# A change to a kernel

A Trainium2 kernel in raw Bass. Each change is traced through the code before it is run; then its result is given, and at the end why.

## The inputs

From the reference program:

~~~python
D_MODEL = 1024
BATCH = 1
SEQ = 256
DEPTH = 2
GRID_W = 64
CTX_LEN = 256
HEAD_DIM = 64
ROPE_BASE = 10000.0
NORM_EPS = 1e-6
NEG_INF = -1e30
Q_BLOCK = 128
DIFF_HEADS = 4
DIFF_WIDTH = DIFF_HEADS * 2 * HEAD_DIM
NA_HEADS = 8
NA_WIDTH = NA_HEADS * HEAD_DIM
NA_MAX_ROWS = 8
NA_COLS = 16
AB_Q_COLS = DIFF_WIDTH + NA_WIDTH
AB_IN = 3 * DIFF_WIDTH + 3 * NA_WIDTH
AB_OUT = DIFF_WIDTH + NA_WIDTH
GQA_HEADS = 16
GQA_KV_HEADS = 4
GQA_GROUP = GQA_HEADS // GQA_KV_HEADS
SWA_WINDOW = 128
C_Q_COLS = GQA_HEADS * HEAD_DIM
C_KV_COLS = GQA_KV_HEADS * HEAD_DIM
C_IN = C_Q_COLS + 2 * C_KV_COLS
FFN_HIDDEN = (8 * D_MODEL + 3 * 256 - 1) // (3 * 256) * 256
N_EVEN = (DEPTH + 1) // 2
N_ODD = DEPTH // 2
DEPTH_2 = 4
N_MIXERS = 3
MEM_LEN = 256
BLOCK = 128
ROPE_THETA = 10000.0
NEG = -1e30
LN_EPS = 1e-5
RMS_EPS = 1e-6
A_HEADS = 16
A_KV_HEADS = 4
A_HEAD_DIM = 64
A_WINDOW = 128
LRU_WIDTH = D_MODEL
LRU_BLOCKS = 4
LRU_BLOCK_W = LRU_WIDTH // LRU_BLOCKS
LRU_CONV = 4
LRU_C = 8.0
def setup_inputs(seed=0):
    out = dict(first_inputs(seed))
    for name, value in second_inputs(seed + 1).items():
        if name != "x":
            out[name + "_2"] = value
    return out
def setup_inputs(seed=0):
    import zlib
    import numpy as np
    out = dict(_drawn_inputs(seed))
    spreads = {}
    factors = {'norm_g': 8.0,
     'diff_lambda': 8.0,
     'diff_sub_g': 8.0,
     'na_rpb': 8.0,
     'attn_sinks': 8.0,
     'final_g': 5.481,
     'a_sinks_2': 7.629,
     'b_conv_b_2': 8.0,
     'b_b_rgate_2': 38.513,
     'b_b_igate_2': 8.0,
     'c_q_norm_2': 8.0,
     'c_kv_norm_2': 8.0,
     'f_conv_b_2': 8.0}
    for name, (base, spread) in spreads.items():
        noise = np.random.default_rng([zlib.crc32(name.encode()), seed]).standard_normal(out[name].shape)
        drawn = base * np.exp(spread * noise) if base else spread * noise
        out[name] = jnp.asarray(drawn.astype(out[name].dtype))
    for name, factor in factors.items():
        out[name] = (out[name] * factor).astype(out[name].dtype)
    return out
~~~

## The kernel

This version passes the check below. Parts that the changes do not touch are left out, as marked.

~~~python
import math
from contextlib import ExitStack
import numpy as np
import concourse.bass as bass
from concourse import mybir
P = 128
T = 256
D = 1024
# ... lines 9 to 15 stand in the diff
N_COND = P + 4 * (KD - 1)
EPS_RMS = 1e-6
EPS_LN = 1e-5
FAR = 1e30
HD = 64
ALPHA = (2.0 * 4) ** 0.25
LAM_INIT = 0.8 - 0.6 * math.exp(-0.3 * 0)
LAYERS2 = 4
QR, KVR = 384, 256
def head_order(kv_heads, group):
    order = []
    for pair in range(kv_heads // 2):
        for g in range(group):
            order += [2 * pair * group + g, (2 * pair + 1) * group + g]
    return order
ORDER = head_order(4, 4)
AXIAL = np.concatenate([np.arange(0, 16), np.arange(32, 48), np.arange(16, 32), np.arange(48, 64)])
PLAIN = np.arange(64)
def head_columns(heads, within, base=0):
    return np.concatenate([base + 64 * h + within for h in heads])
def column_layout():
    sizes = [
        ("cond", 2 * KD), ("ada_b", 2 * 48), ("norm_g", 2 * 2 * KD), ("final_g", KD),
        ("ln_g", 4 * 3 * KD), ("ln_b", 4 * 3 * KD), ("conv_w", 4 * KD), ("conv_b", KD),
        ("rgate_b", KD), ("igate_b", KD), ("lru_lambda", KD), ("q_norm", QR // P), ("kv_norm", KVR // P),
        ("f_conv_w", 4 * 3 * 2 * FT), ("f_conv_b", 4 * 2 * FT), ("sub_g", 1),
        ("diff_lambda", 4 * HD), ("sinks_c", 16), ("sinks_a", 2 * 16),
    ]
    at, n = {}, 0
    for name, size in sizes:
        at[name] = n
        n += size
    return at, n
CONSTS = {"cos_ax": 0, "sin_ax": 256, "cos": 512, "sin": 768, "swap": 1024, "ident": 1152,
          "swa": 1280, "causal": 1536, "band1": 2048, "na": 2560}
N_CONSTS = 2560 + 384
def constants():
    out = np.zeros((P, N_CONSTS), np.float32)
    t = np.arange(T)
    inv = (10000.0 ** (-np.arange(16, dtype=np.float32) / 16)).astype(np.float32)
    row, col = (t // 64).astype(np.float32), (t % 64).astype(np.float32)
    half = np.concatenate([inv[:, None] * row, inv[:, None] * col])
    inv2 = (1.0 / (10000.0 ** (np.arange(0, 64, 2, dtype=np.float32) / 64))).astype(np.float32)
    plain = inv2[:, None] * t.astype(np.float32)
    for name, ang in (("_ax", half), ("", plain)):
        c, s = np.cos(ang).astype(np.float32), np.sin(ang).astype(np.float32)
        out[:, CONSTS["cos" + name]:][:, :T] = np.concatenate([c, c, c, c])
        out[:, CONSTS["sin" + name]:][:, :T] = np.concatenate([-s, s, -s, s])
    p = np.arange(P)
    swap = np.zeros((P, P), np.float32)
    swap[p ^ 32, p] = 1.0
    out[:, CONSTS["swap"]:][:, :P] = swap
    out[:, CONSTS["ident"]:][:, :P] = np.eye(P, dtype=np.float32)
    q, k = p[:, None], p[None, :]
    tri = np.where(k <= q, 0.0, FAR)
    zero = np.zeros((P, P))
    out[:, CONSTS["swa"]:][:, :T] = np.concatenate([np.where(k > q, 0.0, FAR), tri], 1)
    out[:, CONSTS["causal"]:][:, :2 * T] = np.concatenate([zero, tri, zero, zero], 1)
    out[:, CONSTS["band1"]:][:, :2 * T] = np.concatenate([np.where(k >= q, 0.0, FAR), zero, zero, zero], 1)
    qc, kc = p[:, None] % 64, np.arange(384)[None, :] % 64
    start = np.clip(qc - 8, 0, 48)
    out[:, CONSTS["na"]:][:, :384] = np.where((kc >= start) & (kc < start + 16), 0.0, FAR)
    return out
def unit_bases():
    stages = [("ada0a", 16), ("ab", 32 - 8), ("ada0b", 48), ("ab_out", 8), ("ffn_x0", 66), ("ffn_c0", 66),
              ("c_in", 12), ("ada1", 32), ("c_out", 8), ("ffn_x1", 66), ("mem", 16)]
    for l in range(LAYERS2):
        kind = l % 3
        stages += [[(f"a{l}", 12), (f"a{l}_out", 8)],
                   [(f"b{l}_u", 8), (f"b{l}_gate", 2), (f"b{l}_gates", 4), (f"b{l}_gate2", 6), (f"b{l}_out", 8)],
                   [(f"m{l}_down", 6), (f"m{l}_uq", 6), (f"m{l}_ukv", 4), (f"m{l}_out", 8)]][kind]
        stages += [(f"x{l}_q", 8), (f"x{l}_out", 8), (f"f{l}", 66)]
    stages += [("spare", 3)]
    at, n = {}, 0
    for name, size in stages:
        at[name] = n
        n += size
    return at, n
UNITS, N_UNITS = unit_bases()
COLS, N_COLS = column_layout()
class Ledger:
    def __init__(self):
        self.at = {}
    def begin(self, semaphores):
        self.semaphores = semaphores
        self.name_of = {id(s): n for n, s in semaphores.items()}
        self.count = {n: 0 for n in semaphores}
    def mark(self, semaphore, *event):
        name = self.name_of[id(semaphore)]
        self.count[name] += 1
        self.at[event] = (name, self.count[name])
        return semaphore, 1
    def when(self, *event):
        if event not in self.at:
            if self.final:
                raise KeyError(event)
            return next(iter(self.semaphores.values())), 1
        name, value = self.at[event]
        return self.semaphores[name], value
def write_program(nc, ins, out, ledger):
    fp32 = mybir.dt.float32
    fp32r = mybir.dt.float32r
    ALU = mybir.AluOpType
    ACT = mybir.ActivationFunctionType
    AX = mybir.AxisListType
    mark, when = ledger.mark, ledger.when
    with ExitStack() as ctx:
        def sb(name, cols, dt=fp32):
            return ctx.enter_context(nc.sbuf_tensor(name, [P, cols], dt))
        xt = sb("xt", 8 * 2 * T)
        high = sb("high", 8 * 2 * T, fp32r)
        low = sb("low", 8 * 2 * T, fp32r)
        qt = sb("qt", 8 * 2 * T)
        kt = sb("kt", 8 * 2 * T)
# ... lines 130 to 138 stand in the diff
        consts = sb("consts", N_CONSTS)
        mods = sb("mods", 2 * 96)
        gains = sb("gains", 2 * 2 * 2 * KD)
        cond = sb("cond_silu", 2 * KD)
        cond4 = sb("cond4", N_COND, fp32r)
        ada_rows = sb("ada_rows", 512)
        ada_cols = sb("ada_cols", 16)
        small = sb("small", 96)
        soft = sb("soft", 112)
        neg_sinks = sb("neg_sinks", 48)
        ones = sb("ones", P)
        mean_of = sb("mean_of", P)
        rstd = sb("rstd", 2 * T)
        mu = sb("mu", T)
        var = sb("var", 2 * T)
        sums = qt[:, 0:2 * T]
        banks = [ctx.enter_context(nc.psum_tensor(f"bank{b}", [P, 512], fp32)) for b in range(8)]
        semaphores = {}
        def sem(name):
            semaphores[name] = ctx.enter_context(nc.semaphore(name))
            return semaphores[name]
        loaded = [sem(f"unit_loaded_{s}") for s in range(RING)]
        unit_high = sem("unit_high")
        unit_ready = sem("unit_ready")
        unit_used = sem("unit_used")
        columns_loaded = sem("columns_loaded")
        consts_loaded = sem("consts_loaded")
        x_loaded = sem("x_loaded")
        bias_loaded = sem("bias_loaded")
        mem_loaded = sem("mem_loaded")
        proj_ready = sem("proj_ready")
        stats_ready = sem("stats_ready")
        rot_ready = sem("rot_ready")
        scores_ready = sem("scores_ready")
        probs_t_ready = sem("probs_t_ready")
        attn_ready = sem("attn_ready")
        out_t_ready = sem("out_t_ready")
        gu_ready = sem("gu_ready")
        y_ready = sem("y_ready")
        act_done = sem("act_done")
        dve_done = sem("dve_done")
        dve_step = sem("dve_step")
        conv_base = sem("conv_base")
        conv_step = sem("conv_step")
        tanh_ready = sem("tanh_ready")
        glu_half = sem("glu_half")
        hid_value = sem("hid_value")
        hid_rounded = sem("hid_rounded")
        hid_ready = sem("hid_ready")
        stored = sem("stored")
        ledger.begin(semaphores)
        def X(k, s, n=T):
            return xt[:, 2 * T * k + T * s:2 * T * k + T * s + n]
        def hi(k, s, n=T):
            return high[:, 2 * T * k + T * s:2 * T * k + T * s + n]
# ... lines 194 to 220 left out
        def unit(u, at, n):
            a = UNIT * (u % RING) + at
            return ring_high[:, a:a + n], ring_low[:, a:a + n]
        def whole(buffer, u):
            return buffer[:, UNIT * (u % RING):UNIT * (u % RING + 1)]
# ... lines 226 to 337 left out
        def on_scalar(d, n):
            return d["nk"][1] != 512 and n % 2 == 0
        def both(base, s, a):
            at = base + 4 * (s % 4)
            return soft[:, at:at + 4].rearrange("p (i a) -> p a i", a=2)[:, a, :]
        def four(base, s, n=4):
            at = base + 4 * (s % 4)
            return soft[:, at:at + n]
        def one(base, s, a, i):
            at = base + 4 * (s % 4) + 2 * i + a
            return soft[:, at:at + 1]
        def turned(slot):
            return scr[:, 4096 + T * (slot % 4):4096 + T * (slot % 4) + T]
        def tiles_in(buffer, d):
            t, n, s = d["tiles"][0], len(d["tiles"]), d["stream"]
            return buffer[:, :].rearrange("p (k c) -> p k c", c=2 * T)[:, t:t + n, T * s:T * (s + 1)]
        def in_bank(b, n):
            return banks[b][:, 0:T * n].rearrange("p (k c) -> p k c", c=T)
        def diff_pair(n):
            return dict(tiles=[2 * (n % 2), 2 * (n % 2) + 1], stream=n // 2)
        def diff_out(h, s, i):
            return Q2(h)[:, T * s + P * i:T * s + P * (i + 1)]
        def sub_col(base, h, s, i):
            at = base + 2 * (4 * s + h) + i
            return soft[:, at:at + 1]
        def steps_at0():
            return diff_items(0) + diff_items(1) + na_items(0) + na_items(1)
        def turn_plan(items, subs):
            order = []
            for s, d in enumerate(items):
                order += [(s, n) for n in range(len(fulls(d)))]
                if s and not items[s - 1]["diff"]:
                    order.append((s - 1, "ot"))
                if s in subs:
                    order.append(("sub", subs.index(s)))
            order.append((len(items) - 1, "ot"))
            return {key: 4 + n % 2 for n, key in enumerate(order)}
        def ada_fill(plan, slot):
            if plan is None or slot not in plan["slots"]:
                return None
            n, stage = plan["slots"][slot]
            return plan["groups"][n], UNITS[plan["units"]] + 4 * n, stage
        FFNS = ["ffn_x0", "ffn_c0", "ffn_x1"] + [f"f{l}" for l in range(LAYERS2)]
        def ffn_base(name):
            return FT * FFNS.index(name)
        def conv_index(name):
            return FFNS.index(name) - 3
        with nc.Block() as block:
            @block.sync
            def _(sp):
                sp.dma_start(cols[:, :], ins["cols"]).then_inc(columns_loaded, 16)
                stream = ins["units"]
                for u in range(RING):
                    sp.dma_start(whole(ring, u), stream[u]).then_inc(loaded[u], 16)
# ... lines 392 to 402 stand in the diff
                    sp.dma_start(out[k], X(k, 0)).then_inc(stored, 16)
                sp.wait_ge(stored, 16 * KD)
            @block.tensor
            def _(pe):
                reader = {}
                state = {"owed": 0}
                def claim(b):
                    if b in reader:
                        pe.wait_ge(*when(*reader.pop(b)))
                def wait_unit(u):
                    pe.wait_ge(unit_ready, u + 1)
                def release(mm):
                    if state["owed"]:
                        mm.then_inc(unit_used, 1)
                        state["owed"] -= 1
                def product(out, w, x, start, stop, **more):
                    first = pe.matmul(out, w[0], x[0], start=start, stop=False, **more)
                    pe.matmul(out, w[0], x[1], start=False, stop=False, **more)
                    return first, pe.matmul(out, w[1], x[0], start=False, stop=stop, **more)
                def wait_high(u):
                    pe.wait_ge(unit_high, u + 1)
                def product_high(out, w, x, start):
                    first = pe.matmul(out, w[0], x[0], start=start, stop=False)
                    pe.matmul(out, w[0], x[1], start=False, stop=False)
                    return first
                def product_low(out, w, x, stop):
                    return pe.matmul(out, w[1], x[0], start=False, stop=stop)
                def project(st, u0, n_tiles, src, n, depth=KD, ready=None, base=0, per_unit=1, after=None):
                    width = P * per_unit
                    opened = 0
                    if ready and per_unit == 1:
                        opened = min(3, n_tiles)
                        for k in range(depth):
                            pe.wait_ge(*when(*ready(k)))
                            for m in range(opened):
                                if k == 0:
                                    wait_unit(u0 + m)
                                    claim(m)
                                one, mm = product(banks[m][:, 0:n], unit(u0 + m, k * width, P), src(k), k == 0,
                                                  k == depth - 1)
                                release(one)
                                if k == depth - 1:
                                    mm.then_inc(*mark(proj_ready, st, "proj", base + m))
                                    reader[m] = (st, "out", base + m)
                                    state["owed"] += 1
                        for m in range(opened if after else 0):
                            after(m)
                    for m in range(opened, n_tiles):
                        u = u0 + m // per_unit
                        if m % per_unit == 0:
                            wait_high(u)
                        b = m % 4
                        claim(b)
                        for k in range(depth):
# ... lines 457 to 471 left out
                def project_v(st, u0, n_groups, src, tok_tiles, depth=KD, width=T, units=2):
                    n = 0
                    per = depth // units
                    for j in range(n_groups):
                        u = u0 + units * j
# ... lines 477 to 682 left out
                def ffn(name, src, ready):
                    u0, base = UNITS[name], ffn_base(name)
                    assert state["owed"] == 1
                    claim(4)
                    claim(5)
                    def gate_up(r, t, halves=(0, 1)):
                        if t >= 2:
                            pe.wait_ge(hid_ready, r * BODY + (base + t - 1))
                        for half in halves:
                            u = u0 + 3 * t + half - 1
                            out = banks[4 + t % 2][:, T * half:T * (half + 1)]
                            pe.wait_ge(unit_high, r * (3 * BODY) + (u + 1))
                            for k in range(KD):
                                one = product_high(out, unit(u, k * P, P), src(k), k == 0)
                                if k == 0:
                                    one.then_inc(unit_used, 1)
                            pe.wait_ge(unit_ready, r * (3 * BODY) + (u + 1))
# ... lines 700 to 702 left out
                    def down(r, t, first=False, last=False):
                        u = u0 + 3 * t + (3 if last else 4)
                        if last:
                            u = u0 + 3 * FT - 1
                        pe.wait_ge(unit_ready, r * (3 * BODY) + (u + 1))
                        pe.wait_ge(hid_ready, r * BODY + (base + t + 1))
                        for mo in range(KD):
                            one, mm = product(banks[mo // 2][:, T * (mo % 2):T * (mo % 2) + T], unit(u, P * mo, P),
                                              hid_split(t), first and mo % 2 == 0, last, skip_group_check=True)
                            if mo == 0:
                                one.then_inc(unit_used, 1)
# ... lines 714 to 716 left out
                    for k in range(KD):
                        pe.wait_ge(*when(*ready(k)))
                        for m in range(3):
                            if k == 0:
                                wait_unit(u0 + m)
                            one, mm = product(banks[4 + m // 2][:, T * (m % 2):T * (m % 2) + T], unit(u0 + m, k * P, P),
                                              src(k), k == 0 and m != 1, k == KD - 1, skip_group_check=True)
                            if (k == 0 and m == 0) or (k == KD - 1 and m):
                                one.then_inc(unit_used, 1)
# ... lines 726 to 731 left out
                    with pe.Fori(0, (FT - 2) // BODY) as r:
                        for t in range(2, 2 + BODY):
                            gate_up(r, t)
                            down(r, t - 1)
                    down(0, FT - 1, last=True)
# ... lines 737 to 806 left out
                            for k in range(2):
                                if g == 0:
                                    pe.wait_ge(*when(st, "usplit", 2 * (m // 2) + k))
                                one, mm = product(banks[b][:, 0:T],
                                                  unit(u, 512 * (m % 4 // 2) + 256 * k + P * (m % 2), P),
                                                  split(1)(2 * (m // 2) + k), k == 0, k == 1)
                                release(one)
                            if n % 4 == 3:
                                state["owed"] += 1
                            mm.then_inc(*mark(proj_ready, st, "gate", n))
                            reader[b] = (st, "gateout", n)
                        project(st + "g2", UNITS[st + "_gate2"], 6, split(0), T)
                        attended = lambda k, st=st: (st + "y", "y", k)
                    else:
                        st = f"m{l}"
                        project(st + "d", UNITS[st + "_down"], 6, split(0), T, ready=xready)
                        stats(st + "cq", None, tiles=3)
                        rotate(st + "d", 5)
                        stats(st + "ckv", None, tiles=2)
                        project(st + "uq", UNITS[st + "_uq"], 12, split(0), T, depth=3, per_unit=2,
                                ready=lambda k: (st + "cq", "h", k),
                                after=lambda m: rotate(st + "uq", m - 1) if m > 8 else None)
                        up = lambda k: split(0)(4 + k)
                        project(st + "uk", UNITS[st + "_ukv"], 8, up, T, depth=2, per_unit=4,
                                ready=lambda k: (st + "ckv", "h", k),
                                after=lambda m: rotate(st + "uq", 11) if m == 0 else None)
                        for n in range(4):
                            t, u = n % 2, UNITS[st + "_ukv"] + 2 + n // 2
                            wait_unit(u)
                            claim(n)
                            for k in range(2):
                                one, mm = product(banks[n][:, :], tokens(0)(4 + k, t), unit(u, 512 * k, 512),
                                                  k == 0, k == 1)
                                release(one)
                            if t == 1:
                                state["owed"] += 1
                            mm.then_inc(*mark(proj_ready, st, "v", n))
                            reader[n] = (st, "vout", n)
                        needs = ([(st + "uq", "rope", 8 + m) for m in range(4)]
                                 + [(st + "d", "rope", 5), (st + "uq", "out", 7), (st + "uk", "out", 7), (st, "vout", 3)])
                        attention(st + "t", mla_items(), needs)
                        attended = lambda k, st=st: (st + "t", "o", k // 2)
                    project(st + "o", UNITS[st + "_out"], 8, split(0), T, ready=attended,
                            after=stats_summed(f"ln{l}0", xin, True))
                    project(f"x{l}q", UNITS[f"x{l}_q"], 8, split(0), T, ready=lambda k, l=l: (f"ln{l}0", "x", k))
                    mem_needs = [(f"x{l}q", "out", 7)] + ([("mem", "out", 7), ("mem", "vout", 7)] if l == 0 else [])
                    attention(f"x{l}t", mem_items(), mem_needs)
                    project(f"x{l}o", UNITS[f"x{l}_out"], 8, split(0), T,
                            ready=lambda k, l=l: (f"x{l}t", "o", k // 2),
                            after=stats_summed(f"ln{l}1", xin, True))
                    ffn(f"f{l}", split(0), lambda k, l=l: (f"ln{l}1", "x", k))
                    stats(f"ln{l}2", xin, mean=True)
            @block.scalar
            def _(act):
                act.dma_start(consts[:, :], ins["consts"]).then_inc(consts_loaded, 16)
# ... lines 862 to 872 stand in the diff
                    for m in tiles:
                        feed(u0 + m // per_unit)
                        act.wait_ge(*when(st, "proj", m))
                        d = dst(m)
                        act.activation(d, banks[m % 4][:, 0:d.shape[1]], ACT.Copy, scale=scale
                                       ).then_inc(*mark(act_done, st, "out", m))
                def context_half(st, tiles, dst, u0, scale=1.0):
                    for m in tiles:
                        feed(u0 + m)
                        act.wait_ge(*when(st, "proj", m))
                        act.activation(dst(m)[:, T:2 * T], banks[m % 4][:, T:2 * T], ACT.Copy, scale=scale
                                       ).then_inc(*mark(act_done, st, "half", m))
                def feed_each(u0, n):
                    for m in range(n):
                        feed(u0 + m)
                def high_of(st, event, src, s=0, tiles=KD, at=0):
                    for k in range(tiles):
                        act.wait_ge(*when(st, event, k))
                        act.activation(hi(at + k, s), src(k), ACT.Copy).then_inc(*mark(act_done, st, "high", k))
                def gelu(st, tiles, u0):
                    for i, m in enumerate(tiles):
                        feed(u0 + i)
                        act.wait_ge(*when(st, "proj", i))
                        act.activation(vt[:, 2048 + T * m:2048 + T * (m + 1)], banks[i % 4][:, 0:T],
                                       ACT.Gelu_apprx_tanh).then_inc(*mark(act_done, st, "out", i))
                def ada_rows_out(l, g, u):
                    feed(u + 3)
                    act.wait_ge(*when("ada", l, g))
                    act.activation(ada_rows[0:4, :], banks[7][0:4, :], ACT.Copy).then_inc(*mark(act_done, "ada_rows", l, g))
                def ada_cols_out(l, g):
                    act.wait_ge(*when("ada_cols", l, g))
                    if (l, g) != (0, 0):
                        act.wait_ge(*when("mods", *((l, g - 1) if g else (l - 1, 11))))
                    act.activation(ada_cols[:, :], banks[7][:, 0:16], ACT.Copy
                                   ).then_inc(*mark(act_done, "ada_colsread", l, g))
                def squares(st, src, tiles=KD, u0=None):
                    for k in range(tiles):
                        if u0 is not None:
                            feed(u0 + k)
                        act.wait_ge(*when(st, "z", k))
                        act.activation(sq(k), src(k), ACT.Square).then_inc(*mark(act_done, st, "sq", k))
                def root(st, n=T):
                    act.wait_ge(*when(st, "var"))
                    act.activation(rstd[:, 0:n], var[:, 0:n], ACT.Sqrt).then_inc(*mark(act_done, st, "root"))
                def squares_both(st, u0=None):
                    for k in range(KD):
                        if u0 is not None:
                            feed(u0 + k)
                        if st != "n0":
                            act.wait_ge(*when(st + "1", "z", k))
                        act.activation(sq2(k), X2(k), ACT.Square).then_inc(*mark(act_done, st, "sq", k))
                def shifted(st, l, part, s, tiles=range(KD)):
                    for k in tiles:
                        act.wait_ge(*when(st, "t", k))
                        act.activation(hi(k, s), tmp(k), ACT.Identity, bias=mod(l, part, k, s)
# ... lines 928 to 941 left out
                def attention(st, items, ada=None, late=None):
# ... lines 943 to 980 left out
                                                   accum_out=sub_col(SS, h, m, i))
                            a.then_inc(*mark(act_done, "sub", "ss", m, h))
                    def sub_scale(n):
                        d = diff_pair(n)
                        act.wait_ge(*when("sub", "rstd"))
                        for h in d["tiles"]:
                            for i in range(2):
                                x = diff_out(h, d["stream"], i)
                                a = act.activation(x, x, ACT.Identity, scale=sub_col(SR, h, d["stream"], i))
                        a.then_inc(*mark(act_done, "sub", "scaled", n))
                    def sub_high(n):
                        act.wait_ge(*when("sub", "ot", n))
                        act.activation(tiles_in(high, diff_pair(n)), in_bank(turn["sub", n], 2), ACT.Identity,
                                       scale=small[:, 1:2]).then_inc(*mark(act_done, "sub", "high", n))
                    def ada_rest(slot):
                        if ada_fill(ada, slot):
                            group, u, stage = ada_fill(ada, slot)
                            if stage < 3:
                                feed(u + stage)
                            elif stage == 3:
                                ada_rows_out(*group, u)
                            else:
                                ada_cols_out(*group)
                    for s in range(ahead):
                        for a in range(2):
                            exps(s, a)
                    for s in range(last + 1):
                        out_pt(s, 0)
                        ada_rest(5 * s)
                        ada_rest(5 * s + 1)
                        if shallow:
                            exps(s + 1, 0)
                        out_pt(s, 1)
                        if s:
                            out_high(s - 1)
                        if st == "at0" and s in SUB_TURNS:
                            sub_high(SUB_TURNS.index(s))
                        ada_rest(5 * s + 2)
                        if shallow:
                            exps(s + 1, 1)
                        else:
                            exps(s + 2, 0)
                            exps(s + 2, 1)
                        ada_rest(5 * s + 3)
                        ada_rest(5 * s + 4)
                        if s == 1 and late is not None:
                            feed(late)
                        if st == "at0" and s == SUB_ROOT:
                            act.wait_ge(*when("sub", "var"))
                            act.activation(soft[:, SR:SR + 16], soft[:, SS:SS + 16], ACT.Sqrt
                                           ).then_inc(*mark(act_done, "sub", "root"))
                        if st == "at0" and s in SUB_SCALES:
                            sub_scale(SUB_SCALES.index(s))
                    out_high(last)
                    ada_rest(5 * last + 5)
# ... lines 1036 to 1054 stand in the diff
                                w = COLS["f_conv_w"] + (3 * l + 2) * 2 * FT + FT * half + n
                                bb = COLS["f_conv_b"] + l * 2 * FT + FT * half + n
# ... lines 1057 to 1077 stand in the diff
                act.wait_ge(*when("lam_dots"))
                act.activation(small[:, 2:4], small[:, 4:6], ACT.Exp).then_inc(*mark(act_done, "lam_exp"))
                act.wait_ge(*when("lru_abs"))
                act.activation(sm(LRU_NC, 0, 8), sm(LRU_C, 0, 8), ACT.Exp).then_inc(*mark(act_done, "lru_exp"))
                act.wait_ge(*when("lru_exp1"))
                act.activation(sm(LRU_NC, 0, 8), sm(LRU_C, 0, 8), ACT.Ln).then_inc(*mark(act_done, "lru_ln"))
                for g in range(4):
                    ada_rows_out(0, g, UNITS["ada0a"] + 4 * g)
                    ada_cols_out(0, g)
                    if g == 0:
                        act.wait_ge(x_loaded, 16)
                        squares_both("n0")
                    if g == 2:
                        root("n0", 2 * T)
                        act.dma_start(nbias[:, :], ins["bias"]).then_inc(bias_loaded, 16)
                shifted_both("n0", 0, 0)
                context_half("ab", range(0, 4), Q2, UNITS["ab"], scale=-HD ** -0.5)
                evacuate("ab", range(4, 8), Q2, UNITS["ab"], scale=-HD ** -0.5)
                context_half("ab", range(8, 12), lambda m: K2(m - 8), UNITS["ab"])
                evacuate("ab", range(12, 16), lambda m: K2(m - 8), UNITS["ab"])
                feed(UNITS["ada0b"] - 2)
                attention("at0", steps_at0(), ada=ADA0)
                squares_both("f0", u0=UNITS["ab_out"])
                root("f0", 2 * T)
                shifted("f00", 0, 3, 0)
                ffn("ffn_x0", aside=lambda n: shifted("f01", 0, 3, 1, range(4 * n, 4 * n + 4)))
                ffn("ffn_c0")
                squares_both("n1")
                root("n1", 2 * T)
                shifted_both("n1", 1, 0)
                context_half("c_k", range(2), K2, UNITS["c_in"])
                feed_each(UNITS["c_in"] + 2, 8)
                attention("at1", gqa_items(512, band_masks, False, COLS["sinks_c"]), ada=ADA1)
                act.wait_ge(*when("at1", "attn", 7))
                act.dma_start(vt[:, 0:KD * T], ins["mem"]).then_inc(mem_loaded, 16)
                squares("f10", lambda k: X(k, 0), u0=UNITS["c_out"])
                root("f10")
                shifted("f10", 1, 3, 0)
                ffn("ffn_x1")
                act.wait_ge(mem_loaded, 16)
                act.wait_ge(*when("ffn_x1", "y", 3))
                for k in range(KD):
                    act.activation(hi(k, 0), vt[:, T * k:T * (k + 1)], ACT.Copy).then_inc(*mark(act_done, "mem", "high", k))
                squares("last1", lambda k: X(k, 0))
                evacuate("mem", range(8), mem_k, UNITS["mem"])
                root("last1")
                feed(UNITS["mem"] + 14)
                act.wait_ge(*when("mem", "v", 7))
                high_of("last1", "value", lambda k: X(k, 0))
                for l in range(LAYERS2):
                    kind = l % 3
                    if kind == 0:
                        st = f"a{l}"
                        feed_each(UNITS[st], 10)
                        attention(st + "t", gqa_items(256, swa_masks, True, COLS["sinks_a"] + 16 * (l // 3)),
                                  late=UNITS[st] + 11)
                    elif kind == 1:
                        st = f"b{l}"
                        u = UNITS[st + "_u"]
                        for m in range(8):
                            feed(u + m)
                        gelu(st + "g", range(2), u + 8)
                        high_of(st, "u", K1, s=1)
                        for g in range(2):
                            half = HALF_RB if g == 0 else HALF_IB
                            for m in range(8):
                                dst = qt[:, T * m:T * (m + 1)] if g == 0 else kt[:, 2048 + T * m:2048 + T * (m + 1)]
                                feed(UNITS[st + "_gates"] + 2 * g + m // 4)
# ... lines 1146 to 1154 left out
                        feed(u2)
# ... lines 1156 to 1159 left out
                        feed(u2 + 1)
# ... lines 1161 to 1164 left out
                    else:
                        st = f"m{l}"
                        spare = lambda m: vt[:, 2048 + T * m:2048 + T * (m + 1)]
                        evacuate(st + "d", range(5), spare, UNITS[st + "_down"])
                        feed(UNITS[st + "_down"] + 5)
                        for name, m0, tiles in (("cq", 0, 3), ("ckv", 3, 2)):
                            if m0:
                                act.wait_ge(*when(st + "cq", "stats"))
                            for k in range(tiles):
                                act.wait_ge(*when(st + "d", "out", m0 + k))
                                act.activation(sq(k), spare(m0 + k), ACT.Square
# ... lines 1176 to 1181 left out
                        feed(UNITS[st + "_out"] - 1)
                        attention(st + "t", mla_items())
                    for i in range(2):
                        squares(f"ln{l}{i}", lambda k: X(k, 0), u0=UNITS[st + "_out" if i == 0 else f"x{l}_out"])
# ... lines 1186 to 1195 left out
            def _(dve):
# ... lines 1197 to 1470 left out
                def ffn(name, aside=None):
                    base = ffn_base(name)
                    def tile(r, n):
                        b = banks[4 + n % 2]
                        if name[0:3] == "ffn":
                            g, u = b[:, 0:T], b[:, T:2 * T]
                        else:
                            g, u = conv_buf(n, 0), conv_buf(n, 1)
                            l = conv_index(name)
                            cb = FT * l
                            dve.wait_ge(conv_base, r * (2 * BODY) + (2 * (cb + n) + 2))
                            for tap in (1, 0):
                                for half in range(2):
                                    w = COLS["f_conv_w"] + (3 * l + tap) * 2 * FT + FT * half + n
                                    lag = 2 - tap
                                    if tap == 0:
                                        dve.wait_ge(conv_step, r * (4 * BODY) + (4 * (cb + n) + 1 + half))
                                    dst = conv_buf(n, half)
                                    dve.scalar_tensor_tensor(out=dst[:, lag:T], in0=b[:, T * half:T * half + T - lag],
                                                             scalar=cols[:, bass.ds(r * BODY + w, 1)], in1=dst[:, lag:T],
                                                             op0=ALU.mult, op1=ALU.add).then_inc(conv_step, 1)
                            dve.wait_ge(conv_step, r * (4 * BODY) + (4 * (cb + n) + 4))
                        dve.wait_ge(tanh_ready, r * BODY + (base + n + 1))
                        conv = name[0:3] != "ffn"
                        dve.scalar_tensor_tensor(out=glu_buf(n, conv), in0=tanh_buf(n, conv), scalar=1.0, in1=g, op0=ALU.add,
                                                 op1=ALU.mult).then_inc(glu_half, 1)
                        dve.wait_ge(glu_half, r * BODY + (base + n + 1))
                        dve.scalar_tensor_tensor(out=hid(n), in0=glu_buf(n, conv), scalar=0.5, in1=u, op0=ALU.mult,
                                                 op1=ALU.mult).then_inc(hid_value, 1)
                        h, l_ = hid_split(n)
                        dve.wait_ge(hid_rounded, r * BODY + (base + n + 1))
                        dve.tensor_tensor(l_, hid(n), h.bitcast(fp32), ALU.subtract).then_inc(hid_ready, 1)
# ... lines 1503 to 1506 left out
                    with dve.Fori(0, (FT - 2) // BODY) as r:
                        for n in range(2, 2 + BODY):
# ... lines 1509 to 1726 left out
            def _(pool):
                def low_part(r, u):
                    pool.wait_ge(unit_high, r * RING + (u + 1))
                    pool.tensor_tensor(whole(ring_low, u), whole(ring, u), whole(ring_high, u).bitcast(fp32),
                                       ALU.subtract).then_inc(unit_ready, 1)
                with pool.Fori(0, N_UNITS // RING) as r:
                    for u in range(RING):
                        low_part(r, u)
                for u in range(N_UNITS // RING * RING, N_UNITS):
# ... lines 1736 to 1756 left out
def ffn_units(gate, up, down):
    g, u = columns_units(gate), columns_units(up)
    d = [down[P * t:P * (t + 1)] for t in range(FT)]
    out = [g[0], u[0]]
    for t in range(1, FT):
        out += [g[t], u[t], d[t - 1]]
    return out + [d[FT - 1]]
# ... lines 1764 to 1770 left out
def weight_units(x):
# ... lines 1772 to 1817 left out
    stream = np.zeros((N_UNITS, P, UNIT), np.float32)
# ... lines 1819 to 1872 left out
~~~

## The check

Each version is built for the chip and then run in the instruction-level simulator with its race detector on. The run must end, and the outputs must be finite and agree with the reference within bounds. A version can fail by a data race, a semaphore race, a deadlock, NaN or inf, wrong values, a read of memory that it has not written, or a refusal by the build. The simulator fills memory that was never written with NaN and refuses most reads of bytes that still belong to an earlier tile.

## Change 1, to the kernel above

~~~diff
--- before.py
+++ after.py
@@ -9,7 +9,8 @@
 KD = D // P
 UNIT = 1024
 UC = UNIT // KD
-RING = 4
+RING = 6
+AHEAD = 5
 FF = 2816
 FT = FF // P
 BODY = 4
@@ -130,9 +131,10 @@
         vt = sb("vt", 4 * D)
         nbias = sb("nbias", 8 * 384)
         scr = sb("scr", 5120)
+        ring_at = nc.sbuf_base
         ring = sb("ring", RING * UNIT)
+        ring_low = nc.alloc_sbuf_tensor_at("ring_low", [P, RING * UNIT], fp32r, offset=ring_at)
         ring_high = sb("ring_high", RING * UNIT, fp32r)
-        ring_low = sb("ring_low", RING * UNIT, fp32r)
         hid_high = sb("hid_high", 2 * T, fp32r)
         hid_low = sb("hid_low", 2 * T, fp32r)
         cols = sb("cols", N_COLS)
@@ -392,11 +394,11 @@
                 rounds = N_UNITS // RING
                 with sp.Fori(1, rounds) as r:
                     for s in range(RING):
-                        sp.wait_ge(unit_ready, r * RING + (s + 1 - RING))
+                        sp.wait_ge(unit_used, r * RING + (s + 1 - RING))
                         sp.dma_start(whole(ring, s), stream[bass.ds(r * RING + s, 1), :, :].rearrange("a p n -> p (a n)")
                                      ).then_inc(loaded[s], 16)
                 for u in range(rounds * RING, N_UNITS):
-                    sp.wait_ge(unit_ready, u + 1 - RING)
+                    sp.wait_ge(unit_used, u + 1 - RING)
                     sp.dma_start(whole(ring, u), stream[u]).then_inc(loaded[u % RING], 16)
                 for k in range(KD):
                     sp.wait_ge(*when("final", "x", k))
@@ -862,11 +864,9 @@
                 act.dma_start(xt[:, :], ins["x"]).then_inc(x_loaded, 16)
                 fed = [0]
                 def feed(u):
-                    while fed[0] < min(u + RING, N_UNITS):
+                    while fed[0] < min(u + AHEAD, N_UNITS):
                         v = fed[0]
                         act.wait_ge(loaded[v % RING], 16 * (v // RING + 1))
-                        if v >= RING:
-                            act.wait_ge(unit_used, v - RING + 1)
                         act.activation(whole(ring_high, v), whole(ring, v), ACT.Copy).then_inc(unit_high, 1)
                         fed[0] += 1
                 def evacuate(st, tiles, dst, u0, per_unit=1, scale=1.0):
@@ -1036,19 +1036,20 @@
                 def ffn(name, aside=None):
                     base = ffn_base(name)
                     u0 = UNITS[name]
-                    assert fed[0] == u0 + RING - 1
-                    def tile(r, n):
+                    assert fed[0] == u0 + AHEAD - 1
+                    feed(u0)
+                    def tile(r, n, fed_ahead=False):
                         b = banks[4 + n % 2]
                         def feed_tile(units):
                             for e in units:
                                 u = u0 + 3 * n + e
                                 act.wait_ge(loaded[u % RING], r * (48 * BODY // RING) + 16 * (u // RING + 1))
-                                act.wait_ge(unit_used, r * (3 * BODY) + (u - RING + 1))
                                 act.activation(whole(ring_high, u), whole(ring, u), ACT.Copy).then_inc(unit_high, 1)
                         act.wait_ge(gu_ready, r * BODY + (base + n + 1))
                         if name[0:3] == "ffn":
                             act.activation(tanh_buf(n, False), b[:, 0:T], ACT.Tanh, scale=0.5).then_inc(tanh_ready, 1)
-                            feed_tile([3])
+                            if not fed_ahead:
+                                feed_tile([4])
                         else:
                             l = conv_index(name)
                             for half in range(2):
@@ -1057,21 +1058,22 @@
                                 act.activation(conv_buf(n, half), b[:, T * half:T * (half + 1)], ACT.Identity,
                                                scale=cols[:, bass.ds(r * BODY + w, 1)],
                                                bias=cols[:, bass.ds(r * BODY + bb, 1)]).then_inc(conv_base, 1)
-                            feed_tile([3])
+                            if not fed_ahead:
+                                feed_tile([4])
                             act.wait_ge(conv_step, r * (4 * BODY) + (4 * (FT * l + n) + 3))
                             act.activation(tanh_buf(n, True), conv_buf(n, 0), ACT.Tanh, scale=0.5).then_inc(tanh_ready, 1)
-                        feed_tile([4])
+                        feed_tile([5])
                         act.wait_ge(hid_value, r * BODY + (base + n + 1))
                         act.activation(hid_split(n)[0], hid(n), ACT.Copy).then_inc(hid_rounded, 1)
-                        feed_tile([5])
+                        feed_tile([6])
                     for n in range(2):
-                        tile(0, n)
+                        tile(0, n, fed_ahead=n == 0)
                         if aside:
                             aside(n)
                     with act.Fori(0, (FT - 2) // BODY) as r:
                         for n in range(2, 2 + BODY):
                             tile(r, n)
-                    fed[0] = u0 + 3 * FT + 3
+                    fed[0] = u0 + 3 * FT + AHEAD - 1
                 act.wait_ge(columns_loaded, 16)
                 act.activation(cond[:, :], cols[:, COLS["cond"]:COLS["cond"] + 16], ACT.Tanh, scale=0.5
                                ).then_inc(*mark(act_done, "cond_tanh"))
~~~

### Trace

1. The diff, hunk by hunk.
- Constants: `RING` 4 to 6, new `AHEAD = 5`.
- Buffers: `ring_low` leaves its own allocation and is placed at `ring_at`, the bytes of `ring`, as fp32r.
- SP: reload waits move from `unit_ready` to `unit_used`.
- Scalar `feed`: the bound becomes `u + AHEAD`, and the `unit_used` wait goes.
- Scalar `ffn`: new assert, an extra `feed(u0)`, `feed_tile` offsets 3, 4, 5 become 4, 5, 6, its `unit_used` wait goes, tile 0 skips offset 4, and `fed[0]` ends at `u0 + 3 * FT + AHEAD - 1`.

2. Space. A unit is 1024 fp32, or 4096 bytes per partition. Before, there were three rings of 4 units, 49152 bytes. After, two of 6 units, also 49152 bytes. There is no growth. `nc.sbuf_base` is read just before `ring` is allocated; whether it is exactly the offset `ring` receives is not printed, and the Trainium skill does not say.

3. In-place low part. Pool runs `tensor_tensor(whole(ring_low, u), whole(ring, u), whole(ring_high, u).bitcast(fp32), ALU.subtract)`. Output and in0 now have the same addresses, the same element size and the same order, so each element is read before its own replacement is written. All operands lie in SBUF, which GpSimd may use. Could the scalar engine still be reading `ring` for its Copy? No: Pool waits `unit_high >= r*RING + (u+1)`, which that Copy increments on completion.

4. SP reload. Could unit u land over `ring_low` of unit u-6 while TensorE reads it? SP waits `unit_used >= r*RING + (s+1-RING)`. For r=1, s=0 that is 1, meaning unit 0 has been released; for unit 12 it is 7. The increment sits on a matmul issued after the unit's last use, and the PSUM and TensorE pages of the Trainium skill have matmuls complete in program order. TensorE in turn waited on `unit_ready`, so Pool's write precedes it. The old `unit_ready` wait would have been too early for a shared buffer, and the new one fits.

5. The removed `unit_used` waits on the scalar engine. Does the Copy into `ring_high` of slot v%6 still follow the use of unit v-6? It waits `loaded[v % RING] >= 16*(v//RING+1)`. That DMA was issued only after `unit_used >= v-5`, the same value as the removed wait `v - RING + 1`. The order is now transitive. Pool's write follows `unit_high`, so it inherits it. Each slot has its own `loaded` semaphore, and its next DMA is issued only after the earlier one was consumed, so increments do not mix.

6. Does the lookahead tighten anything? Old `feed(u)` reached unit u+3 and needed `unit_used >= u`. New `feed(u)` reaches u+4 and needs `u+4-5 = u-1`, one less. At the start, `feed(3)` reaches unit 7 and needs two units released, where the old one reached unit 6 and needed three. No new cycle shows there.

7. Loop arithmetic in `ffn`. FT=22 and BODY=4, so the Fori makes (22-2)/4 = 5 trips, each covering 12 units, or two rounds of six. `r * (48 * BODY // RING)` is 192//6 = 32 = 16*2, and 12 % 6 = 0, so the static slot `u % RING` remains right over the trips.

8. Entry and exit counts. Before `ffn_x0`, `squares_both("f0", u0=UNITS["ab_out"])` ends with `feed(ab_out+7)`, where ab_out+7 = u0-1, so fed is u0+4, which the assert wants. `feed(u0)` adds unit u0+4. Tile 0 then feeds u0+5 and u0+6; tile 1 feeds u0+7, 8 and 9. A middle trip, r=2 and n=3, gives u0+24 plus 13, 14 and 15. The sequence is contiguous. The last tile, r=4 and n=5 (tile 21), gives u0+48+15+4 to +6, namely u0+67, 68, 69. The exit value is u0+70, the same count. For `ffn_c0` at u0+66, that is its base plus 4, as asserted.

9. Do units u0+66 to u0+69 exist after every FFN? `feed` is clamped by `min(u + AHEAD, N_UNITS)`, but `feed_tile` has no clamp. After `f3` only `("spare", 3)` follows, and no hunk alters it. Bases: ada0a 0, ab 16, ada0b 40, ab_out 88, ffn_x0 96, ffn_c0 162, c_in 228, ada1 240, c_out 272, ffn_x1 280, mem 346, a0 at 362. Layer 0 takes 20+16+66 = 102, to 464. Layer 1 takes 28+16+66 = 110, to 574. Layer 2 takes 24+16+66 = 106, to 680. Layer 3 has 20+16, so `f3` starts at 716 and ends at 782. Spare makes `N_UNITS` 785, with the last unit 784.

10. The old last tile fed u0+66 to u0+68, or 782 to 784, exactly the spare. The new one feeds 783, 784 and 785. Unit 785 is not in the stream. In the code the wait is for static u = 716+15+6 = 737: slot 737 % 6 = 5, value 16*(122+1) = 1968, plus r*32 = 128 at r=4, which is 2096.

11. What does `loaded[5]` reach? SP loads unit 5 first, then one per round: rounds = 785//6 = 130, so slot 5 gets units 5 to 779, 130 loads, 2080. The tail loop covers units 780 to 784, slots 0 to 4 only. Slot 5 never reaches 2096, so the scalar engine stops in `feed_tile([6])` of f3's last tile.

12. Does that stop matter? The wait comes after `hid_split(n)[0]` of tile 21, so TensorE can finish that FFN. The scalar part after the `f3` call is left out, but any later scalar work cannot run, and the scalar queue itself never ends. Nothing else increments `loaded[5]` in the printed lines. The run therefore cannot end whatever follows; a cast of the final outputs as already stored would not change this.

13. Weighing. The aliasing and moved waits are ordered by `unit_used`, `loaded`, `unit_high` and `unit_ready`. The overrun of one unit at the end of the last FFN is certain on every schedule: a wait for 2096 on a semaphore that tops out at 2080. The remaining uncertainty is how the builder treats the fixed-offset allocation. The forecast is a hang.

Verdict before the run: it deadlocks (chance of passing: 4 in 100).

### Result

The version deadlocked.

~~~text
DeadlockException: Deadlock detected!
simulate(): machine quiescent with 48 timeline(s) still parked — deadlock:
  core 0 I-13412: parked on SemWait { wait: SyncWait { sync_type: semaphore, id: 123, ant_name: Some("act_done"), wait_mode: sem_ge_imm, wait_value: Some(962), wait_reg: None }, receive_overhead_ns: 29 }
  core 0 I-136: parked on SemWait { wait: SyncWait { sync_type: semaphore, id: 124, ant_name: Some("dve_done"), wait_mode: sem_ge_imm, wait_value: Some(1231), wait_reg: None }, receive_overhead_ns: 0 }
  core 0 I-16884: parked on SemWait { wait: SyncWait { sync_type: semaphore, id: 105, ant_name: Some("unit_loaded_5"), wait_mode: sem_ge_reg, wait_value: None, wait_reg: Some("Activation_tmp_16830") }, receive_overhead_ns: 8 }
[cut]
~~~

## Trying a fix

Steps 9 to 11 found it: I-16884, parked on "unit_loaded_5" through `Activation_tmp_16830`, likely is the wait for absent unit 785; the rest is cut. `("spare", 3)` must match `fed[0]`'s exit, `AHEAD - 1` past f3. A Python `min` like the one in `feed`, placed inside the `Fori` body, cannot single out its last trip.

~~~diff
--- before.py
+++ after.py
@@ -87,5 +87,5 @@
                    [(f"m{l}_down", 6), (f"m{l}_uq", 6), (f"m{l}_ukv", 4), (f"m{l}_out", 8)]][kind]
         stages += [(f"x{l}_q", 8), (f"x{l}_out", 8), (f"f{l}", 66)]
-    stages += [("spare", 3)]
+    stages += [("spare", AHEAD - 1)]
     at, n = {}, 0
     for name, size in stages:
~~~

`N_UNITS` becomes 786, or 131 full rounds. Slot 5 then gets 131 loads, so `loaded[5]` reaches the awaited 2096. The load of unit 785 needs `unit_used` at 780, which the first matmul of `down` for tile 20 supplies without needing that unit. Both tail loops become empty, and Pool sees 786 increments of `unit_high`. The risk lies in left-out code that assumes three spare units, or in a race that the deadlock hid; neither looks likely. Chance of passing: 87 in 100.

The patched version passed the check.

The pass confirms that one more spare unit lets the run end, and it shows no race behind the deadlock. The patch cures the fault: the requested unit now exists. It keeps the whole change and adds no wait; it costs one more padding unit in the stream. That `unit_used` reaches 780 at tile 20 rests partly on left-out TensorE lines. The patched version was not run on a chip.

## Why change 1 failed

The deciding rule is in the code: a wait must ask for a count that its increments can reach. `feed` is limited by `N_UNITS` and `feed_tile` is not, so only the padding covers what `feed_tile` asks for past the last unit of `f3`. Before the change the offsets ended at 5, and the three spares covered them exactly. By the same arithmetic a chip would hang as well (not run).

The trace in hindsight. The forecast of the trace was right, and steps 9 to 11 decided it. The recount confirms units 783, 784 and 785 for the last tile, and the counts of the `unit_used` waits in steps 4 to 6. Step 2 left open whether `ring_at` is the offset of `ring`, and step 3 took the in-place subtraction as safe element by element. The patched version keeps both and passes, which settles them for the check only, not for the chip. Step 4's claim that each increment follows a unit's last use rests partly on left-out TensorE lines, and step 12 noted the unseen scalar part after `f3`. The trace named no second fault, and the run of the patched version showed none.

To carry over. When a prefetch distance grows in code that feeds ahead without a limit, compute the last unit that the final loop trip asks for and compare it with the padding at the end of the stream and the loads each slot's semaphore receives.
